# A change to a kernel

A Trainium2 kernel in raw Bass. Each change is traced through the code before it is run; then its result is given, and at the end why.

## The inputs

From the reference program:

~~~python
D_MODEL = 1024
BATCH = 1
SEQ = 512
DEPTH = 2
GRID_W = 64
CTX_LEN = 256
NORM_EPS = 1e-6
HEAD_DIM = D_MODEL // 16
GLA_HEADS = 4
GLA_DV = HEAD_DIM
GLA_DK = HEAD_DIM // 2
GLA_GATE_RANK = 16
GLA_TAU = 16.0
GLA_CHUNK = 64
NAT_HEADS = 4
NAT_DH = HEAD_DIM
NAT_WIN_R = 8
NAT_WIN_C = 16
DIFF_HEADS = 4
DIFF_DH = HEAD_DIM
Q_BLOCK = 128
ROPE_BASE = 10000.0
PEER_HEADS = 8
PEER_NKEYS = 128
PEER_EXPERTS = PEER_NKEYS * PEER_NKEYS
PEER_QDIM = 128
PEER_HALF = PEER_QDIM // 2
PEER_TOPK = 16
PEER_TOKEN_BLOCK = 128
GLA_WIDTH = GLA_HEADS * GLA_DV
NAT_WIDTH = NAT_HEADS * NAT_DH
DIFF_WIDTH = DIFF_HEADS * 2 * DIFF_DH
MIX_WIDTH = GLA_WIDTH + NAT_WIDTH + DIFF_WIDTH
PROJ_SIZES = (GLA_HEADS * GLA_DK, GLA_HEADS * GLA_DK, GLA_WIDTH, GLA_WIDTH, GLA_GATE_RANK, GLA_GATE_RANK,
              NAT_WIDTH, NAT_WIDTH, NAT_WIDTH, DIFF_WIDTH, DIFF_WIDTH, DIFF_WIDTH)
PROJ_WIDTH = sum(PROJ_SIZES)
kernel_name = "hybrid_gla_natten_diffattn_peer_dit"
def setup_inputs(seed: int = 0) -> dict:
    key = jax.random.key(seed)
    ks = jax.random.split(key, 21)
    D = D_MODEL
    def nrm(k, shape, s):
        return jax.random.normal(k, shape, jnp.float32) * s
    return {
        "x": nrm(ks[0], (BATCH, SEQ, D), 1.0),
        "c": nrm(ks[1], (BATCH, D), 1.0),
        "ctx": nrm(ks[2], (BATCH, CTX_LEN, D), 1.0),
        "c_ctx": nrm(ks[3], (D,), 1.0),
        "ada_w": nrm(ks[4], (DEPTH, D, 6 * D), 0.5 * D ** -0.5),
        "ada_b": nrm(ks[5], (DEPTH, 6 * D), 0.01),
        "norm1_g": 1.0 + nrm(ks[6], (DEPTH, D), 0.02),
        "norm2_g": 1.0 + nrm(ks[7], (DEPTH, D), 0.02),
        "w_in": nrm(ks[8], (DEPTH, D, PROJ_WIDTH), D ** -0.5),
        "gla_gate_up": nrm(ks[9], (DEPTH, 2, GLA_GATE_RANK, GLA_HEADS * GLA_DK), GLA_GATE_RANK ** -0.5),
        "gla_gate_b": 1.0 + nrm(ks[10], (DEPTH, 2, GLA_HEADS * GLA_DK), 0.1),
        "gla_norm_g": 1.0 + nrm(ks[11], (DEPTH, GLA_WIDTH), 0.02),
        "nat_rpb": nrm(ks[12], (DEPTH, NAT_HEADS, 2 * NAT_WIN_R - 1, 2 * NAT_WIN_C - 1), 0.1),
        "diff_lambda": nrm(ks[13], (DEPTH, 4, DIFF_DH), 0.1),
        "diff_norm_g": 1.0 + nrm(ks[14], (DEPTH, DIFF_WIDTH), 0.02),
        "w_out": nrm(ks[15], (DEPTH, MIX_WIDTH, D), MIX_WIDTH ** -0.5),
        "peer_wq": nrm(ks[16], (DEPTH, D, PEER_HEADS * PEER_QDIM), D ** -0.5),
        "peer_subkeys": nrm(ks[17], (DEPTH, 2, PEER_NKEYS, PEER_HALF), PEER_HALF ** -0.5),
        "peer_u": nrm(ks[18], (DEPTH, PEER_EXPERTS, D), D ** -0.5),
        "peer_v": nrm(ks[19], (DEPTH, PEER_EXPERTS, D), PEER_HEADS ** -0.5),
        "final_g": 1.0 + nrm(ks[20], (D,), 0.02),
    }
def setup_inputs(seed=0):
    import zlib
    import numpy as np
    out = dict(_drawn_inputs(seed))
    spreads = {}
    factors = {'ada_b': 3.184,
     'norm1_g': 5.821,
     'norm2_g': 15.387,
     'gla_gate_b': 5.074,
     'gla_norm_g': 8.0,
     'nat_rpb': 8.0,
     'diff_lambda': 5.866,
     'diff_norm_g': 37.867,
     'final_g': 8.747}
    for name, (base, spread) in spreads.items():
        noise = np.random.default_rng([zlib.crc32(name.encode()), seed]).standard_normal(out[name].shape)
        drawn = base * np.exp(spread * noise) if base else spread * noise
        out[name] = jnp.asarray(drawn.astype(out[name].dtype))
    for name, factor in factors.items():
        out[name] = (out[name] * factor).astype(out[name].dtype)
    return out
~~~

## The kernel

This version passes the check below. Parts that the changes do not touch are left out, as marked.

~~~python
from contextlib import ExitStack
from math import exp as _exp
import numpy as np
import concourse.bass as bass
from concourse import mybir
ALU = mybir.AluOpType
ACT = mybir.ActivationFunctionType
F32 = mybir.dt.float32
U8 = mybir.dt.uint8
U32 = mybir.dt.uint32
AX_X = mybir.AxisListType.X
P = 128
D = 1024
KD = D // P
DEPTH = 2
HIDDEN = 4
# ... lines 17 to 21 left out
EPS = 1e-6
# ... lines 23 to 32 left out
PH, TOPK, NKEYS = 8, 16, 128
SLOTS = PH * TOPK
# ... lines 35 to 39 left out
RING = 8
# ... lines 41 to 70 left out
        self.nc, self.name, self.sems, self.gathers, self.stack = nc, name, [], [], ExitStack()
# ... lines 72 to 109 left out
        self.eng, self.sem, self.count = eng, sem, 0
# ... lines 111 to 120 left out
def row_bcast(ap, n=P):
    return bass.AP(ap.tensor, ap.offset, [[0, n]] + [list(x) for x in ap.ap][-1:])
# ... lines 123 to 126 left out
        mm = nc.tensor.matmul(acc[32 * strip:32 * strip + 2], m.silu[:, :, k], w[:, 512 * strip:512 * strip + 512],
                              start=k == 0, stop=k == KD - 1)
# ... lines 129 to 142 left out
        spread = st.ps("spread", [P, 4, 512])
        cond = st.sb("cond", [2 * KD, P])
        silu_rows = st.sb("silurows", [2 * KD, P])
        rows = st.sb("rows", [P, 512])
        junk = HT[:].rearrange("p k n -> p (k n)")[:, 0:D]
        acc = st.ps("acc", [P, 512])
# ... lines 149 to 152 left out
        silu_ready, used, added, squared = st.sem("silu"), st.sem("used"), st.sem("added"), st.sem("squared")
# ... lines 154 to 231 left out
def mod_row(m, l, ctx, which):
    return m.mods[l].rearrange("s (w d) -> s w d", w=6)[ctx, which]
def norm_modulate(nc, m, l, gain, which, t0, t1, HT, st, block, ht, rows_of, H=None, after=None, ready=False):
    sc, sh, g, junk = rows_of[:, 0:2], rows_of[:, 2:4], rows_of[:, 4], rows_of[:, 5]
    stat = st.sb("stat", [P, 4, NT])
# ... lines 237 to 239 left out
    rows, ssq, mean, root, inv = (st.sem(x) for x in ("mod_rows", "ssq", "mean", "root", "inv"))
    coef, hs, hb, trs, shifts = (st.sem(x) for x in ("coef", "hscaled", "h", "htr", "shifts"))
    ev0, ev1 = ht
    tiles = list(range(t0, t1))
# ... lines 244 to 325 left out
        acc = st.ps("acc", [P, BANKS, 512])
# ... lines 327 to 331 left out
            mod = st.ps("mod", [P, 512])
# ... lines 333 to 457 left out
        m.X = sb("X", [P, NT, D])
# ... lines 459 to 468 left out
        m.ug = [ctx.enter_context(nc.semaphore(f"u_rows{i}")) for i in range(RING)]
        m.vg = [ctx.enter_context(nc.semaphore(f"v_rows{i}")) for i in range(RING)]
# ... lines 471 to 475 left out
def layer(nc, m, l, stop, out):
    t0 = CT if l == DEPTH - 1 else 0
    with nc.sbuf_tensor(f"Y{l}", [P, NT, D], F32) as Y:
        with nc.sbuf_tensor(f"PR{l}", [P, NT, PROJ], F32) as PR:
            with nc.sbuf_tensor(f"HT{l}", [P, KD, TOK], F32) as HT, nc.sbuf_tensor(f"W{l}", [P, PROJ_RING, KD, 512], F32) as w:
# ... lines 481 to 502 left out
def gla(nc, m, l, PR, Y):
# ... lines 504 to 506 left out
    with ExitStack() as ctx:
        def sb(name, shape):
            return ctx.enter_context(nc.sbuf_tensor(f"gla{l}_{name}", shape, F32))
        QT, KT = sb("QT", [P, TOK]), sb("KT", [P, TOK])
        B = sb("B", [P, 2, NT, P + 1])
        QW = sb("QW", [P, 2, TOK])
        S = sb("S", [P, 2, NT, 256])
# ... lines 514 to 522 left out
        U = st.sb("U", [P, 2, 256])
        tr = st.ps("tr", [P, 2, 512])
        Z = st.ps("Z", [P, 2, 1024])
        acc = st.ps("acc", [P, 2, 512])
# ... lines 527 to 643 left out
def gla_scores(nc, m, l, t0, PR, Y, QT, KT, B, QW, S, orders):
    tiles = [(d, t) for d in range(2) for t in range(t0, NT)]
    n_dir = NT - t0
    BANKS = 6
    OPERANDS_AT, EVACUATE_AT = 1, 3
    with Stage(nc, f"glascore{l}") as st:
# ... lines 650 to 653 left out
        A = st.sb("A", [P, 2, HEADS, P])
        levels = A[:].rearrange("p b h i -> p (b h) i")
        sc = st.ps("sc", [P, BANKS, 512])
        O = st.ps("O", [P, 2, 512])
# ... lines 658 to 804 left out
def attention(nc, m, l, PR, Y, kind):
# ... lines 806 to 813 left out
    units = [(t, h) for t in range(tq, NT) for h in range(HEADS)]
# ... lines 815 to 818 left out
    with Stage(nc, f"{kind}{l}") as st:
        QT, KT = st.sb("QT", [P, CQ, 2, TOK]), st.sb("KT", [P, CQ, TOK])
        E = st.sb("E", [P, 2, maps, TOK])
        AT = st.sb("AT", [P, 2, TOK])
        stat = st.sb("stat", [P, 3, 16])
        S = st.ps("S", [P, 2, 1024])
        tr = st.ps("tr", [P, 2, 512])
        O = st.ps("O", [P, 2, 512])
        names = ("prep", "evq", "evk", "scores", "negs", "exps", "sums", "chain", "probs", "trs", "eva", "evb", "outs",
                 "oev")
        prep, evq, evk, scores, negs, exps, sums, chain, probs, trs, eva, evb, outs, oev = (st.sem(x) for x in names)
# ... lines 830 to 1101 left out
        for half in range(2):
# ... lines 1103 to 1106 left out
def search(nc, dve, link, s, sems, ps, n):
# ... lines 1108 to 1111 left out
    for half in range(2):
# ... lines 1113 to 1116 left out
    for half in range(2):
# ... lines 1118 to 1122 left out
    for half in range(2):
# ... lines 1124 to 1127 left out
    for half in range(2):
        nc.vector.max_index(idx[:, half, 8:16], val[:, half, 8:16], s.rest[:, half])
    cand = s.cand[:, 0:PAIRS]
    for first, last, width, at in ((0, WIDE, TOPK, 0), (WIDE, TOPK, WIDE, WIDE * TOPK)):
        rows = last - first
# ... lines 1133 to 1187 left out
    for half in range(2):
# ... lines 1189 to 1219 left out
def retrieve(nc, dve, link, s, sems, ps, l, j, place):
    for h in range(PH):
        yield from search(nc, dve, link, s, sems, ps, PH * j + h)
    shift_scores(nc, s, sems)
    yield from split_places(nc, link, s, 0, PH)
    for first in (0, PH // 2):
        yield from choose(nc, link, s, sems, l, place, first)
    yield from soften(nc, dve, link, s, sems, j, place)
# ... lines 1228 to 1235 left out
def softmax_exp(nc, act, s, sems, j):
    act.wait_ge(sems.shifted, j + 1)
    nc.scalar.activation(s.soft[:], s.soft[:], ACT.Exp).then_inc(sems.soft, 1)
def search_sems(st):
    sems = Model()
    sems.queries, sems.keyed, sems.searched, sems.shifted, sems.soft, sems.chosen, sems.gated, sems.chain = (
        st.sem(x) for x in ("queries", "keyed", "searched", "shifted", "soft", "chosen", "gated", "chain"))
    return sems
def experts(nc, m, l, t0, Y, out):
    tiles = list(range(NT - HIDDEN, NT)) + list(range(CT, NT - HIDDEN)) + list(range(t0, CT))
    T = len(tiles)
    n_heads = T * HEADS
    rstat = m.rstat
    GROUPS, GROUP = 32, 4
    RGROUPS = RING // GROUP
    u_rows, v_rows = (m.a[n].rearrange("l e d -> (l e) d") for n in ("peer_u", "peer_v"))
# ... lines 1252 to 1270 stand in the diff
        s = Model()
        s.U, s.V = st.sb("U", [P, RING, D]), st.sb("V", [P, RING, D])
        w_out, wq = s.U, s.V
        s.H = Y
        s.QT = st.sb("QT", [P, NT, PH, P])
        rows = s.QT[:, 1:NT].rearrange("p t h n -> p t (h n)")
        n_s = len(norm_streams)
        g, sc, sh = rows[:, 0], rows[:, 1:1 + n_s], rows[:, 1 + n_s:1 + 2 * n_s]
        lent = st.sb("lent", [P, KD * TOK])
        HT = lent[:].rearrange("p (k n) -> p k n", n=TOK)
        s.spread, s.part_out = lent[:, 0:P * 32], lent[:, P * 32:P * 32 + D]
        s.G = st.sb("G", [P, 2, D])
# ... lines 1283 to 1285 left out
        s.rows = st.sb("adarows", [2, 2 * CW])
        half_out = st.sb("half", [P, 2, 512])
        gain, s.sub = st.sb("gain", [P, 512]), st.sb("sub", [P, NKEYS])
        stat = st.sb("stat", [P, 3, NT])
# ... lines 1290 to 1295 left out
        s.soft, s.sums = st.sb("soft", [P, SLOTS]), st.sb("sums", [P, 2, PH])
        s.chosen, s.expert, s.gate = st.sb("chosen", [P, 2, SLOTS]), st.sb("expert", [P, 2, SLOTS], U32), st.sb("gate", [P, 2, SLOTS])
        s.turned = st.sb("turned", [P, 2, P], U32)
        s.dots, s.gelu, s.w = st.sb("dots", [P, 2, SLOTS]), st.sb("gelu", [P, SLOTS]), st.sb("w", [P, SLOTS])
        s.iota = m.iota
        acc = st.ps("acc", [P, 2, 2, 512])
        ps = st.ps("keys", [P, 2, 512])
        tr = st.ps("tr", [P, 512])
        mod = st.ps("mod", [P, 512])
        out_acc, turn = acc[:, 0], acc[:, 1]
        sems = search_sems(st)
        ug, vg = m.ug, m.vg
# ... lines 1308 to 1313 left out
        squared, mean, root, hs, qprods, qev, subbed = (st.sem(x) for x in (
            "squared", "mean", "root", "h", "qprods", "qev", "subbed"))
        dots, gelus, weights, sums, scaled, zeroed, gates = (st.sem(x) for x in (
            "dots", "gelus", "weights", "vsums", "scaled", "zeroed", "gates"))
        xdone, next_rows, next_shift, next_coef, next_sq, next_mean, next_root, next_hs = (st.sem(x) for x in (
            "xdone", "nextrows", "nextshift", "nextcoef", "nextsq", "nextmean", "nextroot", "nexth"))
        next_turns, next_ht, next_prods, next_ev = (st.sem(x) for x in ("nextturns", "nextht", "nextprods", "nextev"))
        next_win, next_stored = [st.sem(f"nextw{b}") for b in range(2)], [st.sem(f"nextst{b}") for b in range(4)]
        etr, wtr, turned, spread = (st.sem(x) for x in ("etr", "wtr", "turned", "spread"))
        held_h = st.sem("heldh")
        adas, rows_in, modded, added, stored = (st.sem(x) for x in ("adas", "rowsin", "modded", "added", "stored"))
# ... lines 1325 to 1333 left out
        next_sc, next_sh = (s.QT[:, x].rearrange("p h n -> p (h n)") for x in (4, 5))
        next_g = lent[:, P * 32 + D:P * 32 + 2 * D]
        next_h = Y[:, 0]
# ... lines 1337 to 1356 stand in the diff
        QUERIES = 4 + PH
        def query_banks(i):
            return [tr[:], mod[:]] if i == 0 else [acc[:, 0, 0], acc[:, 0, 1]]
        def wide_columns(x):
            if len(wide) == 2:
                return x[:, wide[0][0] * P:wide[0][0] * P + 2 * P].rearrange("p (b n) -> p b n", b=1)
            return x.rearrange("p (b n) -> p b n", n=2 * P)[:, 0:3:2]
        def wide_bank(h, b):
# ... lines 1365 to 1433 stand in the diff
                sp.dma_start(gain[:], row_bcast(m.a["diff_norm_g"][l])).then_inc(gains, 16)
                sp.dma_start(sub_rows, m.a["peer_subkeys"][l].rearrange("s n d -> n s d")).then_inc(key_in, 16)
                for half, sem in ((0, w_in), (1, w_in2)):
                    cols = slice(512 * half, 512 * half + 512)
                    sp.dma_start(w_out[:, :, cols], m.a["w_out"][l].rearrange("(k p) n -> p k n", p=P)[:, :, cols]).then_inc(sem, 16)
                for x in range(2):
                    sp.dma_start(gate_row[:, x], row_bcast(mod_row(m, l, 1 - x, 2))).then_inc(gate_in, 16)
                sp.dma_start(g, row_bcast(m.a["norm2_g"][l])).then_inc(coef_in, 16)
                for x, stream in enumerate(norm_streams):
                    sp.dma_start(sc[:, x], row_bcast(mod_row(m, l, 1 - stream, 4))).then_inc(coef_in, 16)
                for x, stream in enumerate(norm_streams):
                    sp.dma_start(sh[:, x], row_bcast(mod_row(m, l, 1 - stream, 3))).then_inc(shift_in, 16)
# ... lines 1446 to 1449 left out
                for stream in streams:
                    sp.dma_start(s.G[:, stream], row_bcast(mod_row(m, l, stream, 5))).then_inc(gates, 16)
                if not more:
                    sp.wait_ge(qprods, QUERIES)
                    sp.dma_start(final_g, row_bcast(m.a["final_g"])).then_inc(final_in, 16)
                    for i, t in enumerate(tiles):
                        sp.wait_ge(next_hs, i + 1)
                        sp.dma_start(out[0, (t - CT) * P:(t - CT + 1) * P], Y[:, t]).then_inc(final_out, 16)
                    sp.wait_ge(final_out, 16 * T)
                if more:
                    sp.wait_ge(prods, 2 * T)
                    w, b = m.ada_w[l + 1].rearrange("(k p) n -> p k n", p=P), m.ada_b[l + 1:l + 2]
                    for i in range(CHUNKS):
# ... lines 1463 to 1476 stand in the diff
                            sp.wait_ge(added, i // 2 + 1)
                            sp.dma_start(m.mods[l + 1][:, (i - 1) * CW:(i + 1) * CW], s.rows[:]).then_inc(stored, 16)
                    sp.wait_ge(stored, 16 * (CHUNKS // 2))
                sp.wait_ge(gates, 16 * len(streams))
            @block.scalar
            def _(act):
                def evacuate(kind, i):
                    act.wait_ge(turns, place[kind, i] + 1)
                    nc.scalar.activation(turned_into(kind, i)[:, 0:4], turn[:, 0].rearrange("p (k n) -> p k n", n=P),
                                         ACT.Copy).then_inc(ev0, 1)
                def square(i):
                    act.wait_ge(added1, 2 * i + 2)
                    nc.scalar.activation(Y[:, tiles[i]], m.X[:, tiles[i]], ACT.Square, accum_out=stat[:, 0, i:i + 1]).then_inc(squared, 1)
                def square_root(i):
                    act.wait_ge(mean, i + 1)
                    nc.scalar.activation(stat[:, 2, i:i + 1], stat[:, 1, i:i + 1], ACT.Sqrt).then_inc(root, 1)
                def queries(i):
                    for b, bank in enumerate(query_banks(i)):
                        act.wait_ge(qprods, 2 * i + b + 1)
# ... lines 1496 to 1502 stand in the diff
                evacuate("y", 1)
                square(0)
# ... lines 1505 to 1530 left out
                def next_square(i):
                    act.wait_ge(xdone, i + 1)
                    if i:
                        act.wait_ge(next_sq, i)
                    nc.scalar.activation(half_out[:].rearrange("p a n -> p (a n)"), m.X[:, tiles[i]], ACT.Square,
                                         accum_out=stat[:, 0, i:i + 1]).then_inc(next_sq, 1)
# ... lines 1537 to 1544 left out
                def next_unit(u):
# ... lines 1546 to 1549 left out
                    else:
                        act.wait_ge(next_sq, HIDDEN)
                    nc.scalar.activation(next_out[:, u % 4, 0:WIDTHS[c]], ps[:, u % 2, 0:WIDTHS[c]], ACT.Copy).then_inc(next_ev, 1)
# ... lines 1553 to 1557 left out
                zero = m.iota[:, 0:1]
                nc.scalar.activation(s.spread, stretch(zero, P * 32), ACT.Copy).then_inc(zeroed, 1)
# ... lines 1560 to 1567 stand in the diff
                        act.wait_ge(wtr, j)
                        act.wait_ge(zeroed, 1)
                        act.wait_ge(sums, GROUPS * (j - 1))
                        for c in range(GROUP):
# ... lines 1572 to 1589 stand in the diff
                        load_chunk(1)
                        for i in range(HIDDEN - 1):
                            next_square(i)
# ... lines 1593 to 1595 left out
                        next_square(HIDDEN - 1)
                        for i in range(2, HIDDEN - 1):
                            next_square_root(i)
                            next_turned(i)
                        next_square_root(HIDDEN - 1)
                        for u in range(BEFORE):
# ... lines 1602 to 1610 left out
            def _(pe):
                def transposes(kind, i):
# ... lines 1613 to 1618 left out
                    for k in range(KD):
                        if kind == "y" and k == KD // 2:
                            pe.wait_ge(normed, i + 1)
                        mm = nc.tensor.transpose(turn[:, k // 4, (k % 4) * P:(k % 4 + 1) * P],
                                                 Y[:, tiles[i], k * P:(k + 1) * P], m.ident)
                    mm.then_inc(turns, 1)
                def project_out(i, half):
# ... lines 1626 to 1632 left out
                    for k in range(KD):
                        mm = nc.tensor.matmul(out_acc[:, half], turn_out[:, i % 2, k], w_out[:, k, half * 512:(half + 1) * 512],
                                              start=k == 0, stop=k == KD - 1)
                    mm.then_inc(prods, 1)
                def queries(i, banks=(0, 1)):
# ... lines 1638 to 1642 left out
                    for b, bank in enumerate(query_banks(i)):
# ... lines 1644 to 1647 left out
                        for c in range(4):
                            h = 4 * b + c
                            for k in range(KD):
                                mm = nc.tensor.matmul(bank[:, c * P:(c + 1) * P], wq[:, k, h * P:(h + 1) * P],
                                                      HT[:, k, tiles[i] * P:(tiles[i] + 1) * P], start=k == 0, stop=k == KD - 1)
                        mm.then_inc(qprods, 1)
                def wide_queries(h):
                    pe.wait_ge(qev, 3 + h)
                    for k in range(KD):
                        mm = nc.tensor.matmul(acc[:, 0, h % 2, 0:len(wide) * P].rearrange("p (b n) -> p b n", n=2 * P),
# ... lines 1658 to 1660 left out
                def scores(i, step):
                    if step % 2 == 0:
                        pe.wait_ge(qev, 2 * i + 1 + step // 2 if i < 2 else 4 + 4 * (step // 2 + 1))
                    key_scores(nc, pe, s, sems, ps, 4 * i + step, s.QT[:, i])
# ... lines 1665 to 1695 left out
                def next_turn(i):
# ... lines 1697 to 1703 left out
                    for k in range(KD):
                        mm = nc.tensor.transpose(ps[:, k // 4, (k % 4) * P:(k % 4 + 1) * P], next_h[:, k * P:(k + 1) * P], m.ident)
                    mm.then_inc(next_turns, 1)
                def next_product(u):
                    c, i = units[u]
                    if u == 0:
                        pe.wait_ge(next_ht, 2 * (HIDDEN - 1))
                    elif u == EARLY_UNITS:
                        pe.wait_ge(next_ht, 2 * HIDDEN)
                    if i == 0:
                        pe.wait_ge(next_win[c % 2], 16 * (c // 2 + 1))
                    if u >= 2:
                        pe.wait_ge(next_ev, u - 1)
                    for k in range(KD):
                        mm = nc.tensor.matmul(ps[:, u % 2, 0:WIDTHS[c]], next_HT[:, k, i * P:(i + 1) * P],
                                              next_w[:, c % 2, k, 0:WIDTHS[c]], start=k == 0, stop=k == KD - 1)
                    mm.then_inc(next_prods, 1)
                def modulation(i):
                    pe.wait_ge(adas, 16 * (i + 1))
                    if i >= 2 and i % 2 == 0:
                        pe.wait_ge(added, i // 2)
                    for k in range(KD):
                        mm = nc.tensor.matmul(mod[0:2, i % 2 * CW:i % 2 * CW + CW], m.silu[:, :, k], s.ada[:, k],
                                              start=k == 0, stop=k == KD - 1)
                    mm.then_inc(modded, 1)
                def turn_experts(j):
                    pe.wait_ge(sems.chosen, 2 * j + 2)
                    if j:
                        pe.wait_ge(spread, j)
                    nc.tensor.transpose(tr[:, 0:P], s.chosen[:, j % 2], m.ident).then_inc(etr, 1)
                def first_step():
                    for h in range(PH):
                        if more and h in (0, 4):
# ... lines 1737 to 1761 stand in the diff
                    if j > 1:
                        pe.wait_ge(spread, j - 1)
                    nc.tensor.transpose(tr[:, P:2 * P], s.w[:], m.ident).then_inc(wtr, 1)
# ... lines 1765 to 1804 stand in the diff
                def norm_heads(i):
                    t = tiles[i]
# ... lines 1807 to 1812 left out
                def evacuate(kind, i):
                    dve.wait_ge(turns, place[kind, i] + 1)
                    nc.vector.tensor_copy(turned_into(kind, i)[:, 4:8], turn[:, 1].rearrange("p (k n) -> p k n", n=P)).then_inc(ev1, 1)
# ... lines 1816 to 1835 left out
                finding = retrieve_by_halves(nc, dve, link, s, sems, ps, l)
# ... lines 1837 to 1876 left out
                rest_of_first = finding
                def add_out(j):
                    dve.wait_ge(sums, GROUPS * (j + 1))
                    if j == 0:
                        dve.wait_ge(gates, 16 * len(streams))
# ... lines 1882 to 1888 stand in the diff
                    nc.vector.tensor_tensor(m.X[:, tiles[j]], m.X[:, tiles[j]], s.part_out, ALU.add).then_inc(xdone, 1)
                def weigh(j):
                    dve.wait_ge(gelus, j + 1)
                    dve.wait_ge(sems.gated, j + 1)
# ... lines 1893 to 1919 stand in the diff
                        nc.vector.tensor_scalar(stat[:, 1, i:i + 1], stat[:, 0, i:i + 1], 1.0 / D, EPS, ALU.mult, ALU.add).then_inc(next_mean, 1)
                    else:
                        dve.wait_ge(next_root, i + 1)
                        link(nc.vector.reciprocal(stat[:, 1, i:i + 1], stat[:, 2, i:i + 1]))
                        dve.wait_ge(final_in, 16)
# ... lines 1925 to 1976 stand in the diff
    from concourse import mybir as _mybir
    from concourse.bass_utils import run_bass_kernel_spmd as _run
# ... lines 1979 to 1984 left out
    out = nc.dram_tensor("out_dram", (1, SEQ, D), F32, kind="ExternalOutput").ap()
# ... lines 1986 to 1988 left out
~~~

## The check

Each version is built for the chip and then run in the instruction-level simulator with its race detector on. The run must end, and the outputs must be finite and agree with the reference within bounds. A version can fail by a data race, a semaphore race, a deadlock, NaN or inf, wrong values, a read of memory that it has not written, or a refusal by the build. The simulator fills memory that was never written with NaN and refuses most reads of bytes that still belong to an earlier tile.

## Change 1, to the kernel above

~~~diff
--- before.py
+++ after.py
@@ -1252,19 +1252,12 @@
     more = l + 1 < DEPTH
     CW = 256
     CHUNKS = 6 * D // CW
-    MOD_AT, MOD_ADD = [4, 10, 16, 22], [56, 104]
-    STEP_AT, SIDE_AT = [0, 4, 8, 12], 8
-    EXPERTS_AT, WEIGHTS_AT, WTR_AT = 9, 2, 1
-    OUT_AT, HELD_AT = 28, 40
+    MOD_AT, FIRST_ADD = [4, 22], 104
+    STEP_AT = [0, 4, 8, 12]
+    OUT_AT = 4
     TURNED_AT = [76] + [48] * (T - 1)
-    HELD_STEPS = T - 1 if more else T
-    AHEAD_AT = {0: [92 + 4 * n for n in range(RING)], 1: [96 + 4 * n for n in range(RING)]}
-    LEAD, LAG = RING // 2, RING
-    ALONE = 5 * RING
-    LENT = ALONE // (2 * RING)
-    SIDE_STEP, HELD = 6, 6
-    U_ALL, V_ALL = T * SLOTS, T * SLOTS
-    TAIL = V_ALL - SLOTS - LAG
+    PLACES = 2 * RING
+    V_ALL = T * SLOTS
     streams = [0, 1] if t0 < CT else [0]
     norm_streams = [0, 1] if t0 < CT else [1]
     with Stage(nc, f"experts{l}") as st:
@@ -1337,20 +1330,20 @@
         next_HT = Y[:, NT - HIDDEN:NT].rearrange("p t d -> p (t d)").rearrange("p (k n) -> p k n", k=KD)
         next_out = half_out[:].rearrange("p a (b n) -> p (a b) n", b=2)
         WIDTHS = [240] * 12 + [PROJ - 12 * 240]
-        ROWS_AT = 4 * (T - 1)
+        ROWS_AT = 4 * (T - 1) - 1
         units = [(c, i) for c in range(2) for i in range(HIDDEN - 1)] + [(c, HIDDEN - 1) for c in range(2)]
         units += [(c, i) for c in range(2, len(WIDTHS)) for i in range(HIDDEN)]
         EARLY_UNITS = 2 * (HIDDEN - 1)
         last_unit = {c: max(u for u, x in enumerate(units) if x[0] == c) for c in range(len(WIDTHS))}
-        UNITS_AT = [11, 11, 12, 12, 13, 13] + [g for g in range(15, 32) for _ in range(2)]
-        BEFORE = len(UNITS_AT)
-        TAIL_UNITS_AT = [2 + 2 * n for n in range(len(units) - BEFORE)]
-        TURN_AT = [8, 9, 11, 14]
-        MEAN_AT, SHIFT_AT, COEF_AT = [24, 30, 36, 46], [27, 33, 39, 49], 6
+        TURN_AT = [18, 20, 22, 27]
+        EARLY_AT = [23, 23, 24, 24, 25, 25] + [g for g in range(28, 32) for _ in range(2)]
+        BESIDE_U = 16
+        BEFORE = len(EARLY_AT) + BESIDE_U
+        TAIL_UNITS_AT = [2 + n for n in range(len(units) - BEFORE)]
         CLOSE_AT = [OUT_AT + 12, OUT_AT + 16]
         final_g, final_in, final_out = next_g, st.sem("finalin"), st.sem("finalout")
-        def h_bank(j):
-            return acc[:, 1 if j < 2 else j % 2].rearrange("p a b -> p (a b)")
+        def h_bank():
+            return acc[:, 1].rearrange("p a b -> p (a b)")
         def turned_into(kind, i):
             return turn_out[:, i % 2] if kind == "y" else HT[:, :, tiles[i] * P:(tiles[i] + 1) * P]
         wide = sorted((tiles[i], i) for i in range(2, T))
@@ -1365,69 +1358,54 @@
             return acc[:, 0, h % 2, b * 2 * P:(b + 1) * 2 * P]
         def token(k):
             return 32 * (k % GROUP) + k // GROUP
-        def u_count(n):
-            return 16 * (n // RING + 1 + (LENT if n >= SLOTS else 0))
-        def in_u_ring(v):
-            return v < ALONE and v // RING % 2 == 1 or v >= TAIL and (v - TAIL) // RING % 2 == 1
-        def v_slot(v):
-            b = v % RING
-            if v < ALONE:
-                turn, ring_of = v // (2 * RING) + 1, s.U if in_u_ring(v) else s.V
-                return (ring_of[:, b], ug[b], 16 * (SLOTS // RING + turn)) if in_u_ring(v) else (ring_of[:, b], vg[b], 16 * turn)
-            if v < TAIL:
-                return s.V[:, b], vg[b], 16 * (v // RING - LENT + 1)
-            q = (v - TAIL) // (2 * RING) + 1
-            if in_u_ring(v):
-                return s.U[:, b], ug[b], 16 * (U_ALL // RING + LENT + q)
-            return s.V[:, b], vg[b], 16 * (TAIL // RING - LENT + q)
+        def place_of(n):
+            if n < SLOTS:
+                return s.U[:, n % RING], ug[n % RING], 16 * (n // RING + 1)
+            turn, p = (n - SLOTS) // PLACES, (n - SLOTS) % PLACES
+            if p < RING:
+                return s.V[:, p], vg[p], 16 * (turn + 1)
+            return s.U[:, p - RING], ug[p - RING], 16 * (SLOTS // RING + turn + 1)
+        def u_number(j, k):
+            return 2 * SLOTS * j + k
+        def v_number(v):
+            return 2 * SLOTS * (v // SLOTS) + SLOTS + v % SLOTS
         with nc.Block() as block:
             @block.gpsimd
             def _(pool):
                 pool.wait_ge(prods, 2 * T)
-                def ask_u(j, k):
-                    n = j * SLOTS + k
-                    if k in (0, SLOTS // 2):
-                        pool.wait_ge(sems.chosen, 2 * j + 1 + 2 * k // SLOTS)
-                    if SLOTS <= n < SLOTS + RING:
-                        pool.wait_ge(sums, (ALONE - 2 * RING + k) // GROUP + 1)
-                    elif n >= RING:
-                        pool.wait_ge(dots, n - RING + 1)
-                    pool.indirect_dma_start(s.U[:, n % RING], None, u_rows, bass.IndirectOffsetOnAxis(
-                        ap=s.expert[:, j % 2, k:k + 1], axis=0)).then_inc(ug[n % RING], 16)
-                def ask_v(v):
-                    i, e = v // SLOTS, token(v % SLOTS)
-                    if v == 0:
-                        pool.wait_ge(qprods, QUERIES)
-                    if v % SLOTS == 0:
-                        pool.wait_ge(turned, i + 1)
-                    if v % GROUP == 0:
-                        if RING <= v < 2 * RING:
-                            pool.wait_ge(dots, SLOTS - RING + v % RING + GROUP)
-                        elif TAIL + RING <= v < TAIL + 2 * RING:
-                            pool.wait_ge(dots, U_ALL - RING + v % RING + GROUP)
-                        elif 2 * RING <= v < ALONE or v >= TAIL + 2 * RING:
-                            pool.wait_ge(sums, v // GROUP - 2 * RGROUPS + 1)
-                        elif v >= ALONE:
-                            pool.wait_ge(sums, v // GROUP - RGROUPS + 1)
-                    into, done, _ = v_slot(v)
-                    pool.indirect_dma_start(into, None, v_rows, bass.IndirectOffsetOnAxis(
-                        ap=s.turned[:, i % 2, e:e + 1], axis=0)).then_inc(done, 16)
+                def wait_free(n):
+                    if n < RING:
+                        return
+                    if n < SLOTS:
+                        was = n - RING
+                    elif n < SLOTS + RING:
+                        if n == SLOTS:
+                            pool.wait_ge(qprods, QUERIES)
+                        return
+                    else:
+                        was = n - PLACES
+                    j, k = was // (2 * SLOTS), was % (2 * SLOTS)
+                    if k < SLOTS:
+                        pool.wait_ge(dots, SLOTS * j + k + 1)
+                    elif k % GROUP == 0:
+                        pool.wait_ge(sums, GROUPS * j + (k - SLOTS) // GROUP + 1)
                 for j in range(T):
                     for k in range(SLOTS):
-                        ask_u(j, k)
-                        if j == 1 and LEAD <= k < SLOTS + LEAD - ALONE:
-                            ask_v(ALONE + k - LEAD)
-                        elif j < 2 and k in AHEAD_AT[j]:
-                            ask_v(j * SLOTS + AHEAD_AT[j].index(k))
-                        elif j >= 2 and (j - 1) * SLOTS + k - LAG >= SLOTS + RING:
-                            ask_v((j - 1) * SLOTS + k - LAG)
-                    if j == 0:
-                        for v in range(RING, ALONE):
-                            ask_v(v)
-                for v in range(TAIL, V_ALL):
-                    ask_v(v)
-                for v in range(V_ALL - 2 * RING, V_ALL):
-                    _, done, count = v_slot(v)
+                        if k in (0, SLOTS // 2):
+                            pool.wait_ge(sems.chosen, 2 * j + 1 + 2 * k // SLOTS)
+                        wait_free(u_number(j, k))
+                        into, done, _ = place_of(u_number(j, k))
+                        pool.indirect_dma_start(into, None, u_rows, bass.IndirectOffsetOnAxis(
+                            ap=s.expert[:, j % 2, k:k + 1], axis=0)).then_inc(done, 16)
+                    pool.wait_ge(turned, j + 1)
+                    for v in range(j * SLOTS, (j + 1) * SLOTS):
+                        e = token(v % SLOTS)
+                        wait_free(v_number(v))
+                        into, done, _ = place_of(v_number(v))
+                        pool.indirect_dma_start(into, None, v_rows, bass.IndirectOffsetOnAxis(
+                            ap=s.turned[:, j % 2, e:e + 1], axis=0)).then_inc(done, 16)
+                for v in range(V_ALL - PLACES, V_ALL):
+                    _, done, count = place_of(v_number(v))
                     pool.wait_ge(done, count)
             @block.sync
             def _(sp):
@@ -1463,14 +1441,14 @@
                         if i:
                             sp.wait_ge(modded, i)
                         sp.dma_start(s.ada, w[:, :, i * CW:(i + 1) * CW]).then_inc(adas, 16)
+                        if i == ROWS_AT:
+                            sp.wait_ge(sems.searched, PH * T)
+                            sp.dma_start(next_g, row_bcast(m.a["norm1_g"][l + 1])).then_inc(next_rows, 16)
+                            sp.dma_start(next_sc, row_bcast(mod_row(m, l + 1, 0, 1))).then_inc(next_rows, 16)
+                            sp.dma_start(next_sh, row_bcast(mod_row(m, l + 1, 0, 0))).then_inc(next_shift, 16)
                         if i % 2 == 0:
                             if i:
                                 sp.wait_ge(stored, 16 * (i // 2))
-                            if i == ROWS_AT:
-                                sp.wait_ge(sems.searched, PH * T)
-                                sp.dma_start(next_g, row_bcast(m.a["norm1_g"][l + 1])).then_inc(next_rows, 16)
-                                sp.dma_start(next_sc, row_bcast(mod_row(m, l + 1, 0, 1))).then_inc(next_rows, 16)
-                                sp.dma_start(next_sh, row_bcast(mod_row(m, l + 1, 0, 0))).then_inc(next_shift, 16)
                             for row in range(2):
                                 sp.dma_start(s.rows[row:row + 1], b[:, i * CW:(i + 2) * CW]).then_inc(rows_in, 16)
                         else:
@@ -1496,7 +1474,7 @@
                         nc.scalar.activation(s.QT[:, i, 4 * b:4 * b + 4], bank.rearrange("p (h n) -> p h n", n=P),
                                              ACT.Copy).then_inc(qev, 1)
                 def hold_h(j):
-                    nc.scalar.activation(h_bank(j), s.H[:, tiles[j]], ACT.Copy).then_inc(held_h, 1)
+                    nc.scalar.activation(h_bank(), s.H[:, tiles[j]], ACT.Copy).then_inc(held_h, 1)
                 act.wait_ge(means, 1)
                 nc.scalar.activation(rstat[:, 2, 0:n_heads], rstat[:, 1, 0:n_heads], ACT.Sqrt).then_inc(roots, 1)
                 evacuate("y", 0)
@@ -1560,8 +1538,6 @@
                 for j in range(T + 1):
                     if j:
                         act.wait_ge(dots, SLOTS * j)
-                        if j == 1:
-                            hold_h(1)
                         if j > 1:
                             act.wait_ge(weights, j - 1)
                         nc.scalar.activation(s.gelu[:], s.dots[:, (j - 1) % 2], ACT.Gelu_apprx_tanh).then_inc(gelus, 1)
@@ -1572,18 +1548,13 @@
                             into = bass.AP(s.spread.tensor, s.spread.offset + c * 32 * 32, [[KD * TOK, P], [33, 32]])
                             ins = nc.scalar.activation(into, tr[:, P + 32 * c:P + 32 * c + 32], ACT.Copy)
                         ins.then_inc(spread, 1)
-                        if 2 <= j < HELD_STEPS:
-                            act.wait_ge(scaled, j - 1)
+                        if j < T:
                             hold_h(j)
-                    for i in [j - 2] if 2 <= j < T else [T - 2, T - 1] if j == T else []:
+                            softmax_exp(nc, act, s, sems, j)
                         if not more:
-                            next_square(i)
-                            act.wait_ge(next_mean, i + 1)
-                            nc.scalar.activation(stat[:, 2, i:i + 1], stat[:, 1, i:i + 1], ACT.Sqrt).then_inc(next_root, 1)
-                    if j == 1:
-                        softmax_exp(nc, act, s, sems, 1)
-                    if 0 < j < T - 1:
-                        softmax_exp(nc, act, s, sems, j + 1)
+                            next_square(j - 1)
+                            act.wait_ge(next_mean, j)
+                            nc.scalar.activation(stat[:, 2, j - 1:j], stat[:, 1, j - 1:j], ACT.Sqrt).then_inc(next_root, 1)
                     if more and j == T - 1:
                         act.wait_ge(sems.searched, PH * T)
                         load_chunk(0)
@@ -1737,25 +1708,28 @@
                             modulation(h // 4)
                         wide_queries(h)
                     turn_experts(0)
-                    scores(1, 0)
-                    for n in (2, 3):
-                        if more:
-                            modulation(n)
-                    scores(1, 1)
-                def beside(j, g):
+                def beside_u(j):
+                    turn_experts(j)
+                    if more:
+                        modulation(4 * j)
+                        modulation(4 * j + 1)
+                        if j == T - 1:
+                            for u in range(len(EARLY_AT), BEFORE):
+                                next_product(u)
+                def beside_v(j, g):
                     if j < T - 1 and g in STEP_AT:
                         scores(j + 1, STEP_AT.index(g))
                     if more and g in MOD_AT:
-                        modulation(4 * j + MOD_AT.index(g))
-                    if g == EXPERTS_AT:
-                        turn_experts(j)
-                    if more and j == T - 1:
+                        modulation(4 * j + 2 + MOD_AT.index(g))
+                    if more and j == T - 2:
                         for i in range(HIDDEN):
                             if TURN_AT[i] == g:
                                 next_turn(i)
-                        for u in range(BEFORE):
-                            if UNITS_AT[u] == g:
+                        for u in range(len(EARLY_AT)):
+                            if EARLY_AT[u] == g:
                                 next_product(u)
+                    if more and j == T - 1 and g in TAIL_UNITS_AT:
+                        next_product(BEFORE + TAIL_UNITS_AT.index(g))
                 def turn_weights(j):
                     pe.wait_ge(weights, j)
                     pe.wait_ge(turned, j)
@@ -1765,40 +1739,28 @@
                 def weighted_sum(i, g):
                     if g == 0:
                         pe.wait_ge(spread, i + 1)
-                        if i >= 2:
-                            pe.wait_ge(scaled, i - 1)
+                        if i:
+                            pe.wait_ge(scaled, i)
                     V = i * GROUPS + g
                     for c in range(GROUP):
-                        _, done, count = v_slot(V * GROUP + c)
+                        _, done, count = place_of(v_number(V * GROUP + c))
                         pe.wait_ge(done, count)
                     for half in range(2):
                         for c in range(GROUP):
                             e = 32 * c + g
-                            mm = nc.tensor.matmul(acc[32 * c:32 * c + 32, i % 2, half], s.spread[:, e * 32:e * 32 + 32],
-                                                  v_slot(V * GROUP + c)[0][:, 512 * half:512 * half + 512],
+                            mm = nc.tensor.matmul(acc[32 * c:32 * c + 32, 0, half], s.spread[:, e * 32:e * 32 + 32],
+                                                  place_of(v_number(V * GROUP + c))[0][:, 512 * half:512 * half + 512],
                                                   start=g == 0, stop=g == GROUPS - 1)
                     mm.then_inc(sums, 1)
-                first_step()
-                turn_weights(1)
-                ahead, behind = ALONE // GROUP, LAG // GROUP
-                for g in range(GROUPS + ahead):
-                    if g in (0, 3):
-                        scores(1, 2 + g // 3)
-                    if g >= ahead:
-                        beside(1, g - ahead)
-                    if g < GROUPS:
-                        weighted_sum(0, g)
-                for j in range(2, T + 1):
-                    for g in range(GROUPS if j < T else GROUPS + behind):
-                        if g == WTR_AT:
-                            turn_weights(j)
-                        if j < T:
-                            beside(j, g)
-                        elif more and g in TAIL_UNITS_AT:
-                            next_product(BEFORE + TAIL_UNITS_AT.index(g))
-                        V = (j - 1) * GROUPS + g - behind
-                        if V >= GROUPS:
-                            weighted_sum(V // GROUPS, V % GROUPS)
+                for j in range(T):
+                    if j == 0:
+                        first_step()
+                    else:
+                        beside_u(j)
+                    turn_weights(j + 1)
+                    for g in range(GROUPS):
+                        beside_v(j, g)
+                        weighted_sum(j, g)
             @block.vector
             def _(dve):
                 link = Chain(dve, sems.chain)
@@ -1882,7 +1844,7 @@
                     if j:
                         dve.wait_ge(xdone, j)
                     stream = 1 if tiles[j] < CT else 0
-                    nc.vector.tensor_tensor(s.part_out, acc[:, j % 2].rearrange("p a b -> p (a b)"), s.G[:, stream],
+                    nc.vector.tensor_tensor(s.part_out, acc[:, 0].rearrange("p a b -> p (a b)"), s.G[:, stream],
                                             ALU.mult).then_inc(scaled, 1)
                     yield
                     dve.wait_ge(scaled, j + 1)
@@ -1893,27 +1855,28 @@
                     if j:
                         dve.wait_ge(wtr, j)
                     nc.vector.tensor_tensor(s.w[:], s.gate[:, j % 2], s.gelu[:], ALU.mult).then_inc(weights, 1)
-                def next_norm(k):
-                    if k == COEF_AT:
-                        dve.wait_ge(next_rows, 32)
-                        nc.vector.scalar_tensor_tensor(out=next_sc, in0=next_sc, scalar=1.0, in1=next_g,
-                                                       op0=ALU.add, op1=ALU.mult).then_inc(next_coef, 1)
-                    elif k in MEAN_AT:
-                        i = MEAN_AT.index(k)
-                        dve.wait_ge(next_sq, i + 1)
-                        nc.vector.tensor_scalar(stat[:, 1, i:i + 1], stat[:, 0, i:i + 1], 1.0 / D, EPS, ALU.mult, ALU.add).then_inc(next_mean, 1)
-                    elif k in SHIFT_AT:
-                        i = SHIFT_AT.index(k)
-                        dve.wait_ge(next_root, i + 1)
-                        if i:
-                            dve.wait_ge(next_turns, i)
-                        else:
-                            dve.wait_ge(next_coef, 1)
-                            dve.wait_ge(next_shift, 16)
-                        link(nc.vector.reciprocal(stat[:, 1, i:i + 1], stat[:, 2, i:i + 1]))
-                        link(nc.vector.scalar_tensor_tensor(out=next_h, in0=m.X[:, tiles[i]], scalar=stat[:, 1, i:i + 1], in1=next_sc,
-                                                            op0=ALU.mult, op1=ALU.mult))
-                        nc.vector.tensor_tensor(next_h, next_h, next_sh, ALU.add).then_inc(next_hs, 1)
+                def next_coefficients():
+                    dve.wait_ge(next_rows, 32)
+                    nc.vector.scalar_tensor_tensor(out=next_sc, in0=next_sc, scalar=1.0, in1=next_g,
+                                                   op0=ALU.add, op1=ALU.mult).then_inc(next_coef, 1)
+                def next_average(i):
+                    dve.wait_ge(next_sq, i + 1)
+                    nc.vector.tensor_scalar(stat[:, 1, i:i + 1], stat[:, 0, i:i + 1], 1.0 / D, EPS, ALU.mult, ALU.add).then_inc(next_mean, 1)
+                def next_norm(i):
+                    dve.wait_ge(next_root, i + 1)
+                    if i:
+                        dve.wait_ge(next_turns, i)
+                    else:
+                        dve.wait_ge(next_coef, 1)
+                        dve.wait_ge(next_shift, 16)
+                    link(nc.vector.reciprocal(stat[:, 1, i:i + 1], stat[:, 2, i:i + 1]))
+                    link(nc.vector.scalar_tensor_tensor(out=next_h, in0=m.X[:, tiles[i]], scalar=stat[:, 1, i:i + 1], in1=next_sc,
+                                                        op0=ALU.mult, op1=ALU.mult))
+                    nc.vector.tensor_tensor(next_h, next_h, next_sh, ALU.add).then_inc(next_hs, 1)
+                def add_rows(i):
+                    dve.wait_ge(modded, 2 * (i + 1))
+                    dve.wait_ge(rows_in, 32 * (i + 1))
+                    nc.vector.tensor_tensor(s.rows[:], s.rows[:], mod[0:2], ALU.add).then_inc(added, 1)
                 def close(i, part):
                     if part == 0:
                         dve.wait_ge(next_sq, i + 1)
@@ -1925,52 +1888,48 @@
                         nc.vector.scalar_tensor_tensor(out=Y[:, tiles[i]], in0=m.X[:, tiles[i]], scalar=stat[:, 1, i:i + 1], in1=final_g,
                                                        op0=ALU.mult, op1=ALU.mult).then_inc(next_hs, 1)
                 for j in range(T):
-                    finding = retrieve(nc, dve, link, s, sems, ps, l, j + 1, (j + 1) % 2) if j + 1 < T else iter(())
-                    adding = add_out(j - 2) if j >= 2 else iter(())
+                    adding = add_out(j - 1) if j else iter(())
                     for k in range(SLOTS):
-                        n = j * SLOTS + k
-                        dve.wait_ge(ug[n % RING], u_count(n))
-                        if j < HELD_STEPS and k == (0 if j < 2 else HELD_AT):
+                        rows, done, count = place_of(u_number(j, k))
+                        dve.wait_ge(done, count)
+                        if k == 0:
                             dve.wait_ge(held_h, j + 1)
-                        h = h_bank(j) if j < 2 or HELD_AT <= k and j < HELD_STEPS else s.H[:, tiles[j]]
-                        nc.vector.tensor_tensor_reduce(out=s.U[:, n % RING], in0=s.U[:, n % RING], in1=h,
+                        nc.vector.tensor_tensor_reduce(out=rows, in0=rows, in1=h_bank(),
                                                        scale=1.0, scalar=0.0, op0=ALU.mult, op1=ALU.add,
                                                        accum_out=s.dots[:, j % 2, k:k + 1]).then_inc(dots, 1)
-                        if j >= 2 and k == WEIGHTS_AT:
-                            weigh(j - 1)
                         if k in (OUT_AT, OUT_AT + 2):
                             next(adding, None)
                         elif k == TURNED_AT[j]:
                             dve.wait_ge(etr, j + 1)
                             nc.vector.tensor_copy(s.turned[:, j % 2], tr[:, 0:P]).then_inc(turned, 1)
-                        elif j == 0 and next(rest_of_first, "all chosen") is None:
-                            pass
-                        elif k >= SIDE_AT and (j or k % SIDE_STEP == 0):
-                            next(finding, None)
-                        if more and j == T - 1:
-                            next_norm(k)
-                        if not more and j >= 2 and k in CLOSE_AT:
-                            close(j - 2, CLOSE_AT.index(k))
-                        if more and k in MOD_ADD:
-                            i = 2 * j + MOD_ADD.index(k)
-                            dve.wait_ge(modded, 2 * (i + 1))
-                            dve.wait_ge(rows_in, 32 * (i + 1))
-                            nc.vector.tensor_tensor(s.rows[:], s.rows[:], mod[0:2], ALU.add).then_inc(added, 1)
+                        elif j == 0:
+                            next(rest_of_first, None)
+                        if not more and j and k in CLOSE_AT:
+                            close(j - 1, CLOSE_AT.index(k))
+                        if more and k == FIRST_ADD:
+                            add_rows(2 * j)
                     if j == 0:
                         for _ in soften(nc, dve, link, s, sems, 0, 0):
                             pass
-                        for _ in range(HELD):
-                            next(finding, None)
-                        weigh(0)
-                        for _ in finding:
+                    weigh(j)
+                    if j < T - 1:
+                        for _ in retrieve(nc, dve, link, s, sems, ps, l, j + 1, (j + 1) % 2):
                             pass
-                weigh(T - 1)
-                for j in (T - 2, T - 1):
-                    for _ in add_out(j):
-                        pass
-                    if not more:
-                        close(j, 0)
-                        close(j, 1)
+                    if more and j == T - 2:
+                        next_coefficients()
+                        for i in range(HIDDEN - 1):
+                            next_average(i)
+                        for i in range(HIDDEN):
+                            if i == HIDDEN - 2:
+                                next_average(HIDDEN - 1)
+                            next_norm(i)
+                    if more:
+                        add_rows(2 * j + 1)
+                for _ in add_out(T - 1):
+                    pass
+                if not more:
+                    close(T - 1, 0)
+                    close(T - 1, 1)
 def kernel(**inputs):
     import numpy as _np
     import concourse.bacc as _bacc
~~~

### Trace

1. Hunks in order.
- Constants: `MOD_AT`, `STEP_AT`, `OUT_AT` and `TURNED_AT` change; the LEAD/LAG/ALONE/TAIL scheme goes; `PLACES` = 16.
- Next-layer schedule: `ROWS_AT` is one lower; `EARLY_AT` and `BESIDE_U` are new, and `TAIL_UNITS_AT` changes. `h_bank` is always `acc[:,1]`.
- `place_of`, `u_number` and `v_number` number all gathers over s.U, s.V, `ug` and `vg`.
- gpsimd: all U gathers of a tile, then all V gathers.
- sync: the next-layer row loads move out of the even branch.
- scalar: `hold_h(j)`, `softmax_exp(j)` and `next_square(j-1)` per tile.
- tensor: `beside_u`, `beside_v`, weighted sums of the same tile, always in `acc[:,0]`.
- vector: `add_out(j-1)`, retrieval drained after `weigh(j)`, next-layer norm at j = T-2.

2. Sizes. Layer 0 has tiles [2,3,4,5,0,1], so T = 6 and `more` is true. Layer 1 has [2,3,4,5], so T = 4. No allocation grows.

3. Do slots and free-waits name the same place? n=0..127 use `s.U[n%8]`, with counts 16..256. n=128..135 use V[0..7], count 16, after `qprods` 12, which frees wq. n=136+b uses U[b], count 16*(16+0+1)=272. Its `was` is 120+b, which is U[b], and the wait is dots 121+b. n=144 uses V[0]; was=128, wait sums 1. n=145..147 skip the wait, but the same sums increment frees the whole group. Tile 1, k=0: n=256, was=240, sums 28+1=29, the group holding v 112..115. k=16: was=256, dots 129. Tile 1 V, n=384: was=368, k=112, dots 128+113. All agree. The last n of layer 0 is 1535, and the final pool loop waits on all sixteen places.

4. Can two gathers share one semaphore in flight? The Trainium skill's DMA page warns that a shared semaphore can fill from the later DMA. Here gather n follows dots or sums of n-16, and that consumer already waited `done, count`. Each of `ug[b]` and `vg[b]` has one gather in flight. Closed.

5. Tables read by the gathers. `s.turned[:, j%2]` is rewritten at k=48 of tile j. At k=4 the vector queue has already waited sums 32*j, so V gathers of tile j-2 have landed. `s.expert[(j+1)%2]` is rewritten in `retrieve` after tile j's dots; gathers of tile j-1 were each waited by dots. `s.chosen` of tile j-1 was transposed before turned j. Closed.

6. PSUM `acc[:,1]`. `hold_h(j)` writes after dots 128*j, so tile j-1's reads are over; dots at k=0 wait held_h j+1. `acc[:,0]`: `weighted_sum(j,0)` waits scaled j, raised by `add_out(j-1)` at k=4, which waited sums 32*j. For tile 0 it follows spread 1, after the wide queries. Different banks otherwise. The PSUM page's rule of waiting by bank holds.

7. PSUM `tr`. `turn_experts(j)` waits spread j, so the scalar reads of the weights half are done. `turn_weights(j+1)` waits turned j+1, so the vector read of `tr[:,0:P]` is done. `s.w` is rewritten only after wtr j, `s.gelu` only after weights j-1.

8. Is there a cycle among the engines at tile 1? Vector ends tile 0 dots, softens, and `weigh(0)` waits gelus 1. Scalar at j=1 gives gelus 1 on dots 128. PE gives wtr 1, scalar gives spread 1, held_h 2, then waits shifted 2. PE issues scores(1,0) at g=0, then sums. Vector drains retrieve(1), raising shifted 2, and waits soft 2. The softmax stands behind `hold_h(1)`, which has no further wait. Tile 1's k=4 waits sums 32; V gathers of tile 0 precede U gathers of tile 1 in the pool queue. No cycle.

9. Modulation. Tile j runs chunks 4j, 4j+1, 4j+2 and 4j+3; the last is 23, so all 24 are met. modulation(4j+2) waits added 2j+1, from k=104 of tile j, which needs modded 4j+2 from `beside_u` (or `first_step`). modulation(4j+4) waits added 2j+2, from the end of tile j. `stored` and `rows_in` keep their alternation: pair i needs 32*(i+1).

10. Rows at i=19. sync waits modded 19, which is chunk 18 at PE `beside_v(4,4)`, then searched 48. Retrieval of tile 5 runs in vector iteration 4 and needs scores at g 0,4,8,12. It needs nothing from sync, so 48 is reached and `next_coefficients` gets next_rows 32. The mods read (`which` 0 and 1) are chunks 0..7, already waited by stored 16*9. next_sc and next_sh are `s.QT[:,4]` and `s.QT[:,5]`, whose last score read precedes searched 48.

11. Norm at the end of iteration 4. `next_h` is Y[:,0], tiles[4]; `hold_h(4)` copied it before tile 4's dots. `next_HT` is Y[:,2:6], tiles 0..3, also held. Y[:,1], tile 5, is untouched. next_square(3) needs xdone 4, given at k=6 of tile 4. Vector: averages 0..2, norm 0, norm 1, average 3, norm 2, norm 3. The printed scalar order has square 3 before root 2, and average 3 comes before norm 2 needs that root. PE turns 0,1,2 at g=18,20,22 are each met by norms without sums from a later tile. weighted_sum(4,·) has spread 5, raised by scalar before the squares.

12. Units. There are 6+2+44=52. Early: 6 at g 23..25, turn 3 at 27, 8 at 28..31, so 14. Beside U: 16, BEFORE=30. Tail: 22 at g 2..23. The order of the fourth turn after six units is kept. PE runs units 14..29 before `turn_weights(6)`, and scalar runs its 30 before gelu of tile 5, so both stand on the same side. Tile 5 dots need only gathers and held_h 6.

13. Does load_chunk(0) now overlap choose and soften of tile 5? Before, dots 640 followed that retrieval; now retrieval follows dots 640, and only shifted 6 and searched 48 are waited. If `next_w` shared the choice scratch, this would race. Its definition is left out. Its use spans 2*8*240=3840 floats, which would fit QT tiles 0..3 (4096), beside next_sc and next_sh in tiles 4 and 5, and the searched wait would suit that. The printed lines do not settle it.

14. Layer 1. Scalar at j: hold, softmax, next_square(j-1) waiting xdone j, from vector k=6. close at k=16 waits next_sq j, then root and k=20. `close` writes Y[:,tiles[j-1]], held already. The tail at T = 4 matches add_out(3) then close(3).

15. Does draining the generators remove spacing that a same-engine read relied on? The former code already drained `finding` and `soften` back to back for tile 0. `next_norm` uses `link` and the next_coef wait between dependents, and `add_out` waits scaled j+1.

16. No fault was found. The riskiest new access is the U-gather reuse of places last read by the weighted sums, closed by `pool.wait_ge(sums, GROUPS * j + (k - SLOTS) // GROUP + 1)`. The open remainder is the unseen storage of `next_w`. The forecast is a pass.

Verdict before the run: it passes the check (chance of passing: 84 in 100).

### Result

The version passed the check. It also gave the right result on a Trainium2 chip.

## Why change 1 passed

A near version deadlocked:

~~~text
DeadlockException: Deadlock detected!
simulate(): machine quiescent with 16 timeline(s) still parked — deadlock:
  core 0 I-10562: parked on SemWait { wait: SyncWait { sync_type: semaphore, id: 178, ant_name: Some("experts0_added"), wait_mode: sem_ge_imm, wait_value: Some(10), wait_reg: None }, receive_overhead_ns: 0 }
  core 0 I-10755: parked on SemWait { wait: SyncWait { sync_type: semaphore, id: 150, ant_name: Some("experts0_nextmean"), wait_mode: sem_ge_imm, wait_value: Some(1), wait_reg: None }, receive_overhead_ns: 8 }
[cut]
~~~

From that version to this one (the hunks that bear on the fault; one other is left out):

~~~diff
--- before.py
+++ after.py
@@ -1331,5 +1331,5 @@
         next_out = half_out[:].rearrange("p a (b n) -> p (a b) n", b=2)
         WIDTHS = [240] * 12 + [PROJ - 12 * 240]
-        ROWS_AT = 4 * (T - 1)
+        ROWS_AT = 4 * (T - 1) - 1
         units = [(c, i) for c in range(2) for i in range(HIDDEN - 1)] + [(c, HIDDEN - 1) for c in range(2)]
         units += [(c, i) for c in range(2, len(WIDTHS)) for i in range(HIDDEN)]
@@ -1442,12 +1442,12 @@
                             sp.wait_ge(modded, i)
                         sp.dma_start(s.ada, w[:, :, i * CW:(i + 1) * CW]).then_inc(adas, 16)
+                        if i == ROWS_AT:
+                            sp.wait_ge(sems.searched, PH * T)
+                            sp.dma_start(next_g, row_bcast(m.a["norm1_g"][l + 1])).then_inc(next_rows, 16)
+                            sp.dma_start(next_sc, row_bcast(mod_row(m, l + 1, 0, 1))).then_inc(next_rows, 16)
+                            sp.dma_start(next_sh, row_bcast(mod_row(m, l + 1, 0, 0))).then_inc(next_shift, 16)
                         if i % 2 == 0:
                             if i:
                                 sp.wait_ge(stored, 16 * (i // 2))
-                            if i == ROWS_AT:
-                                sp.wait_ge(sems.searched, PH * T)
-                                sp.dma_start(next_g, row_bcast(m.a["norm1_g"][l + 1])).then_inc(next_rows, 16)
-                                sp.dma_start(next_sc, row_bcast(mod_row(m, l + 1, 0, 1))).then_inc(next_rows, 16)
-                                sp.dma_start(next_sh, row_bcast(mod_row(m, l + 1, 0, 0))).then_inc(next_shift, 16)
                             for row in range(2):
                                 sp.dma_start(s.rows[row:row + 1], b[:, i * CW:(i + 2) * CW]).then_inc(rows_in, 16)
@@ -1860,7 +1860,7 @@
                     nc.vector.scalar_tensor_tensor(out=next_sc, in0=next_sc, scalar=1.0, in1=next_g,
                                                    op0=ALU.add, op1=ALU.mult).then_inc(next_coef, 1)
-                    for i in range(HIDDEN):
-                        dve.wait_ge(next_sq, i + 1)
-                        nc.vector.tensor_scalar(stat[:, 1, i:i + 1], stat[:, 0, i:i + 1], 1.0 / D, EPS, ALU.mult, ALU.add).then_inc(next_mean, 1)
+                def next_average(i):
+                    dve.wait_ge(next_sq, i + 1)
+                    nc.vector.tensor_scalar(stat[:, 1, i:i + 1], stat[:, 0, i:i + 1], 1.0 / D, EPS, ALU.mult, ALU.add).then_inc(next_mean, 1)
                 def next_norm(i):
                     dve.wait_ge(next_root, i + 1)
@@ -1918,5 +1918,9 @@
                     if more and j == T - 2:
                         next_coefficients()
+                        for i in range(HIDDEN - 1):
+                            next_average(i)
                         for i in range(HIDDEN):
+                            if i == HIDDEN - 2:
+                                next_average(HIDDEN - 1)
                             next_norm(i)
                     if more:
~~~

The easiest place to break is the loop through sync and vector at the end of iteration j = 4 of layer 0. There `next_coefficients()` waits `next_rows` 32 ahead of `add_rows(9)`, which alone raises `added` to 10. Now `ROWS_AT` is 19, and the row loads stand before the odd branch's `sp.wait_ge(added, i // 2 + 1)`, also 10. Their waits, `modded` 19 and `searched` 48, are met before vector blocks.

The near version put them at i = 20, behind that wait at i = 19. Sync needed `added` 10, and vector needed the rows before it could give it. The message shows a wait on `experts0_added` for 10, likely sync's, and a wait on `experts0_nextmean` for 1, scalar's, since vector had made no average. Vector's own wait is cut, so the pairing is read from the code. The rule is in-order waiting on each engine, taken from the code.

The near version also averaged all four tiles before the first norm. Average 3 needs `next_square(HIDDEN - 1)`, which follows left-out scalar lines. If those turn tiles 0 and 1, as is likely, that is a second cycle (not run); the split `next_average` avoids it.

The trace in hindsight. No single step decided it. Steps 9 to 11 walked the region, but step 10 never set the row loads against `added` 10, the order that the near run shows to be decisive.

Step 1 is false in part: the diff leaves `TURNED_AT` as it was, and `STEP_AT` keeps its value `[0, 4, 8, 12]`. Step 4 is false for the first tile's U gathers: for n = 8 to 127, `wait_free` takes `was = n - RING`, so gather n follows the dots of n-8. One gather per semaphore in flight still holds there.

Step 10 is false in "It needs nothing from sync": the scores at g = 8 and 12 queue behind `modulation(18)`, which waits `adas` 304 from sync. That load is issued at i = 18, so it closes.

Step 12 is false in "need only gathers and held_h 6": vector also stops at k = 4 for `sums` 160, at k = 48 for `etr` 6, and at k = 104 in `add_rows(10)` for `modded` 22 and `rows_in` 352, all met.

Step 13 guessed at the storage of `next_w`; the pass reports no race there in the simulator. Step 11 passed over the left-out scalar lines before square 3. Step 16 named another access as the riskiest.

To carry over. When side work moves to the end of an iteration, check that each load it waits for is issued ahead of every wait, on the issuing queue, that only later work of the same iteration can meet.
